# A change to a kernel

A Trainium2 kernel in raw Bass. Each change is traced through the code before it is run; then its result is given, and at the end why.

## The inputs

From the reference program:

~~~python
D_MODEL = 1024
BATCH = 1
SEQ = 256
DEPTH = 1
HEAD_DIM = 64
N_BRANCH = 4
BRANCH_WIDTH = D_MODEL // 2
SWA_HEADS = BRANCH_WIDTH // HEAD_DIM
SWA_KV_HEADS = SWA_HEADS // 4
SWA_WINDOW = 128
SWA_BLOCK = 128
CONV_CH = BRANCH_WIDTH
CONV_WIDTH = 31
FOX_HEADS = BRANCH_WIDTH // HEAD_DIM
FOX_QBLOCK = 128
FOX_FGATE_BIAS = 3.0
MOBA_HEADS = BRANCH_WIDTH // HEAD_DIM
MOBA_BLOCK = 256
MOBA_TOPK = 3
MOBA_QCHUNK = 128
D_FF = 2816
FFN_CONV_WIDTH = 3
REL_BUCKETS = 32
REL_MAX_DIST = 128
N_BIAS_HEADS = SWA_HEADS + MOBA_HEADS
EPS = 1e-6
NEG = -1e30
IN_SIZES = (
    SWA_HEADS * HEAD_DIM, SWA_KV_HEADS * HEAD_DIM, SWA_KV_HEADS * HEAD_DIM,
    2 * CONV_CH,
    FOX_HEADS * HEAD_DIM, FOX_HEADS * HEAD_DIM, FOX_HEADS * HEAD_DIM, FOX_HEADS,
    MOBA_HEADS * HEAD_DIM, MOBA_HEADS * HEAD_DIM, MOBA_HEADS * HEAD_DIM,
    N_BRANCH * D_MODEL,
)
D_IN = sum(IN_SIZES)
IN_SPLITS = tuple(int(s) for s in np.cumsum(IN_SIZES)[:-1])
CHUNK = 64
Q_BLOCK = 128
X_HEADS = 4
def setup_inputs(seed=0):
    out = dict(first_inputs(seed))
    for name, value in second_inputs(seed + 1).items():
        if name != "x":
            out[name + "_2"] = value
    return out
def setup_inputs(seed=0):
    import zlib
    import numpy as np
    out = dict(_drawn_inputs(seed))
    spreads = {}
    factors = {'sinks': 3.907,
     'lambda_k2_2': 3.256,
     'xattn_norm_g_2': 5.12,
     'mem_norm_g_2': 5.295,
     'b_gu_2': 47.185,
     'b_down_2': 54.216,
     'final_norm_g_2': 7.928,
     'ffn_norm_g_2': 6.332,
     'b_router_2': 8.0}
    for name, (base, spread) in spreads.items():
        noise = np.random.default_rng([zlib.crc32(name.encode()), seed]).standard_normal(out[name].shape)
        drawn = base * np.exp(spread * noise) if base else spread * noise
        out[name] = __import__('jax').numpy.asarray(drawn.astype(out[name].dtype))
    for name, factor in factors.items():
        out[name] = (out[name] * factor).astype(out[name].dtype)
    return out
~~~

## The kernel

This version passes the check below. Parts that the changes do not touch are left out, as marked.

~~~python
import math
from contextlib import ExitStack
import concourse.bass as bass
import numpy as np
from concourse import mybir
F32 = mybir.dt.float32
F32R = mybir.dt.float32r
I32 = mybir.dt.int32
ALU = mybir.AluOpType
ACT = mybir.ActivationFunctionType
AX = mybir.AxisListType
P = 128
S = 256
TT = S // P
D = 1024
KT = D // P
BR = D // 2
BT = BR // P
HD = 64
SWA_H, KV_H = 8, 2
SWA_WINDOW = 128
FOX_H = MOBA_H = 8
CONV_W = 31
D_FF = 2816
FT = D_FF // P
BUCKETS, MAX_DIST = 32, 128
BIAS_H = SWA_H + MOBA_H
EPS1, EPS2 = 1e-6, 1e-5
NEG = -1e30
DIFF_H, DIFF_V = 4, 128
CHUNK = 64
ROT, THETA = 16, 500000.0
LAM_INIT = 0.8 - 0.6 * math.exp(-0.3 * 0)
X_H, X_HD = 4, 256
POOL_W = (2, 4, 8, 16)
NE, TOPK = 32, 4
ALPHA, LIMIT = 1.702, 7.0
CAP = 64
OVER = S * TOPK // (CAP + 1)
TOEP = 384
SIZES = dict(qa=512, ka=128, va=128, ub=1024, qc=512, kc=512, vc=512, fc=8, qd=512, kd=512, vd=512, gz=4 * D)
# ... lines 42 to 45 left out
SLOT = 2048
RING = 4
HIGHS = 2
AREAS = 29480
SMALL = 1848
def shape_constants():
# ... lines 52 to 59 left out
    for head in range(P // HD):
# ... lines 61 to 70 left out
    parts["iota2"] = np.tile(np.arange(CAP), (P, 2))
# ... lines 72 to 98 left out
    def __init__(self, handle):
        self.handle, self.count = handle, 0
def tokens(after):
    if isinstance(after, tuple) and after and isinstance(after[0], Signal):
        return [after]
    return [t for a in after for t in tokens(a)]
class Queue:
    def __init__(self, done):
        self.done, self.items, self.seen = done, [], {}
    def waits(self, after):
        need = {}
        for s, v in tokens(after):
            if self.seen.get(s, 0) < v:
                need[s] = max(need.get(s, 0), v)
        self.seen.update(need)
        return [(s.handle, v) for s, v in need.items()]
    def __call__(self, emit, after=()):
        self.done.count += 1
        self.items.append((self.waits(after), emit, self.done.handle, 1))
        return (self.done, self.done.count)
    def matmuls(self, products, after=()):
        for n, (out, lhs, rhs, start, stop, own) in enumerate(products):
            def emit(e, out=out, lhs=lhs, rhs=rhs, start=start, stop=stop):
                return e.matmul(out, lhs, rhs, start=start, stop=stop, skip_group_check=True)
            waits = self.waits([after if n == 0 else (), own])
            last = n == len(products) - 1
            self.items.append((waits, emit, self.done.handle if last else None, 1))
        self.done.count += 1
        return (self.done, self.done.count)
    def transposes(self, pairs, ident, after=()):
        for n, (out, src) in enumerate(pairs):
            def emit(e, out=out, src=src):
                return e.transpose(out, src, ident)
            last = n == len(pairs) - 1
            self.items.append((self.waits(after if n == 0 else ()), emit, self.done.handle if last else None, 1))
        self.done.count += 1
        return (self.done, self.done.count)
    def load(self, signal, transfers, after=()):
        for n, (dst, src) in enumerate(transfers):
            def emit(e, dst=dst, src=src):
                return e.dma_start(dst, src(e) if callable(src) else src)
            self.items.append((self.waits(after if n == 0 else ()), emit, signal.handle, 16))
            signal.count += 16
        return (signal, signal.count)
class Split:
    def __init__(self, hi, lo):
        self.hi, self.lo = hi, lo
    def __getitem__(self, where):
        return Split(self.hi[where], self.lo[where])
def thrice(out, lhs, rhs, start, stop, after):
    return [(out, lhs.hi, rhs.hi, start, False, after), (out, lhs.hi, rhs.lo, False, False, ()),
            (out, lhs.lo, rhs.hi, False, stop, ())]
class Buffer:
    def __init__(self, ap, signal=None):
        self.ap, self.landed, self.free, self.held = ap, signal, [], False
class Pool:
    def __init__(self, buffers):
        self.idle = list(buffers)
    def take(self):
        b = self.idle.pop(0)
        assert not b.held
        b.held = True
        return b
    def release(self, b, readers):
        b.free, b.held = [readers], False
        self.idle.append(b)
def interleave(*stages):
    live = [iter(s) for s in stages]
    while live:
        for s in list(live):
            try:
                next(s)
            except StopIteration:
                live.remove(s)
def hybrid_moe_program(nc, a, out, const_cols):
    ctx = ExitStack()
    with ctx:
        def sem(name):
            return Signal(ctx.enter_context(nc.semaphore(name)))
        byte_at, f32r_areas = {}, {}
        def sb(name, n, parts=P, dt=F32):
            at = -(-nc.sbuf_base // 32) * 32
            t = ctx.enter_context(nc.sbuf_tensor(name, [parts, n], dt))
            byte_at[t.name], f32r_areas[t.name] = at, []
            return t
        def rounded(ap):
            t, n = ap.tensor, ap.shape[1]
            at = ap.offset % t.shape[1]
            over = nc.alloc_sbuf_tensor_at(f"{t.name}_f32r_{len(f32r_areas[t.name])}", [P, n], F32R,
                                           offset=byte_at[t.name] + 4 * at)
            f32r_areas[t.name].insert(0, (at, n, over))
            return ap
        def f32r(ap):
            part, at = divmod(ap.offset, ap.tensor.shape[1])
            first, n, over = next(r for r in f32r_areas[ap.tensor.name] if r[0] <= at < r[0] + r[1])
            return bass.AP(over, part * n + at - first, [[n, ap.ap[0][1]], *ap.ap[1:]])
        n_const = sum(w for _, w in const_cols.values())
        const_sb = sb("const_sb", n_const)
        cols_sb = sb("cols_sb", 4 * P)
# ... lines 198 to 202 left out
        arena = sb("arena", arena_n)
        flag_sb = ctx.enter_context(nc.sbuf_tensor("flag_sb", [P, 32], I32))
        pos_i = ctx.enter_context(nc.sbuf_tensor("pos_i", [P, S], I32))
        bank_t = [ctx.enter_context(nc.psum_tensor(f"bank{i}", [P, 512], F32)) for i in range(8)]
        banks = Pool([Buffer(t) for t in bank_t])
        diag_dram = nc.dram_tensor("diag_dram", (BIAS_H, TOEP), F32).ap()
        def C(name, p0=0, p1=P):
            at, w = const_cols[name]
            return const_sb[p0:p1, at:at + w]
        ident, ones = C("ident"), C("ones")
        pe, act, dve, pool = (Queue(sem(n)) for n in ("pe_done", "act_done", "dve_done", "pool_done"))
        sp = Queue(sem("sp_unused"))
        def fence():
            return [(q.done, q.done.count) for q in (pe, act, dve, pool) if q.done.count]
        def tt(o, x, y, op, after=()):
            return dve(lambda e: e.tensor_tensor(o, x, y, op), after)
        def ts(o, x, s1, op1, s2=None, op2=None, after=()):
            if op2 is None:
                return dve(lambda e: e.tensor_scalar(o, x, s1, None, op1), after)
            return dve(lambda e: e.tensor_scalar(o, x, s1, s2, op1, op2), after)
        def stt(o, x, s, y, op1, op2, after=()):
            return dve(lambda e: e.scalar_tensor_tensor(out=o, in0=x, scalar=s, in1=y, op0=op1, op1=op2), after)
        def af(o, x, f, after=(), **k):
            return act(lambda e: e.activation(o, x, f, **k), after)
        def recip(o, x, after=()):
            return dve(lambda e: e.reciprocal(o, x), after)
        def neg_max(o, x, after=()):
            return dve(lambda e: e.tensor_reduce(o, x, AX.X, ALU.max, negate=True), after)
        def evac(o, x, after, on):
            if on is act:
                return af(o, x, ACT.Copy, after)
            return dve(lambda e: e.tensor_copy(o, x), after)
        free_at = [0]
        def area(n, *dims):
            at = free_at[0]
            free_at[0] += n
            assert free_at[0] <= AREAS, free_at[0]
            return arena[:, at:at + n]
        def tiles(ap, n):
            return ap.rearrange("p (n s) -> p n s", n=n)
        def slot(i):
            return arena[:, AREAS + i * SLOT:AREAS + (i + 1) * SLOT]
        slots = [0]
        def grow(ap, free):
            b = Buffer(rounded(ap), sem(f"slot{slots[0]}_loaded"))
            b.free = free
            slots[0] += 1
            return b
# ... lines 251 to 254 left out
        ahead, depth = {}, [1]
        def split_ahead(q, made, steps):
            place, got = ahead[q][-depth[0]], []
            for n, (emit, after) in enumerate(steps):
                made.count += 1
                q.items.insert(place + n, ([(s.handle, v) for s, v in tokens(after)], emit, made.handle, 1))
                got.append((made, made.count))
            ahead[q] = [ahead[q][1] + len(steps), len(q.items)]
            return got
        def unit(transfers, split=True):
            b = ring.take()
            b.token = sp.load(b.landed, [(v(b.ap), src) for v, src in transfers], after=b.free)
            if split:
                b.high = highs.take()
                parts = [(f32r(b.high.ap[:, c:c + SLOT // 2]), f32r(b.ap[:, c:c + SLOT // 2]), b.ap[:, c:c + SLOT // 2])
                         for c in (0, SLOT // 2)]
                r = split_ahead(act, hi_made, [(lambda e, hi=hi, full=full: e.activation(hi, full, ACT.Copy),
                                                [b.token, b.high.free]) for hi, _, full in parts])
                b.halves = split_ahead(dve, lo_made, [
                    (lambda e, hi=hi, lo=lo, full=full: e.tensor_tensor(lo, full, hi, ALU.subtract), [b.token, rh])
                    for rh, (hi, lo, full) in zip(r, parts)])
            return b
        def weights_of(u, view):
            return Split(view(f32r(u.high.ap)), view(f32r(u.ap)))
        def release_unit(u, readers):
            highs.release(u.high, readers)
            ring.release(u, readers)
        def split_tile(hi, x, after):
            hi, lo = f32r(hi), f32r(x)
            r = af(hi, x, ACT.Copy, after)
            return tt(lo, x, hi, ALU.subtract, [after, r])
        def both(hi, lo):
            return Split(f32r(hi), f32r(lo))
        def columns(w, c0, n=256):
            return unit([(lambda s: s[:, 0:KT * n].rearrange("p (k n) -> p k n", k=KT),
                          w[:, c0:c0 + n].rearrange("(k p) n -> p k n", p=P))])
        def small_load(name, dst, src, queue=act, after=()):
            return queue.load(sem(name), [(dst, src)], after)
        x = tiles(x_sb[:, :], KT)
        h = tiles(rounded(h_sb[:, :]), KT)
        xin = area(2 * D).rearrange("p (t d) -> p t d", t=TT)
        first_cols = 4 * P
        first_loaded = small_load("first_loaded", const_sb[:, 0:first_cols], a["consts"][:, 0:first_cols], queue=sp)
        x_loaded = small_load("x_loaded", xin, a["x"][0].rearrange("(t p) d -> p t d", p=P), queue=sp)
        rest_loaded = small_load("rest_loaded", const_sb[:, first_cols:], a["consts"][:, first_cols:], queue=sp)
        const_loaded = [first_loaded, rest_loaded]
        rows_in = [
            [("ln1_g", a["ln1_g"][0], 8), ("b_gate", a["b_gate"][0], 32), ("conv_b", a["conv_b"][0], 4),
             ("conv_ln_g", a["conv_ln_g"][0], 4), ("conv_ln_b", a["conv_ln_b"][0], 4), ("ln2_g", a["ln2_g"][0], 8),
             ("ffn_b", a["ffn_conv_b"][0], 44), ("final_g", a["final_g"], 8)],
            [("tap0", a["ffn_conv_w"][0, 0], 44), ("tap1", a["ffn_conv_w"][0, 1], 44),
             ("attn_g", a["attn_norm_g_2"][0], 8), ("xattn_g", a["xattn_norm_g_2"][0], 8),
             ("mem_g", a["mem_norm_g_2"][0], 8), ("ffn_g", a["ffn_norm_g_2"][0], 8)],
            [("tap2", a["ffn_conv_w"][0, 2], 44), ("pool_scale", a["pool_scale_2"][0], 4),
             ("subln", a["subln_g_2"][0], 1)],
            [("conv_w", a["conv_w"][0], CONV_W * BT)],
        ]
        rows_sb = area(4 * P)
        col_at, rows_loaded = {}, []
        for t, group in enumerate(rows_in):
            r = 0
            s = sem(f"rows{t}_loaded")
            for name, src, n in group:
                flat = src if len(src.shape) == 1 else src.rearrange("a b -> (a b)")
                token = act.load(s, [(rows_sb[r:r + n, t * P:(t + 1) * P], flat.rearrange("(r p) -> r p", p=P))])
                col_at[name] = t * P + r
                r += n
            rows_loaded.append((token, r))
        def col(name, i=0):
            return cols_sb[:, col_at[name] + i:col_at[name] + i + 1]
        sm_at = [0]
        def small(n, p1=P):
            at = sm_at[0]
            sm_at[0] += -(-n // 8) * 8
            assert sm_at[0] <= SMALL
            return small_sb[0:p1, at:at + n]
        relb = small(BIAS_H, BUCKETS + 1)
        relb_ones = dve(lambda e: e.memset(relb, 1.0))
        relb_loaded = small_load("relb_loaded", relb[0:BUCKETS, :], a["rel_bias"], after=relb_ones)
        bfg = small(1, FOX_H)
        bfg_loaded = small_load("bfg_loaded", bfg, a["b_fgate"][0].rearrange("(h o) -> h o", o=1))
        sinks = small(SWA_H)
        sinks_loaded = small_load("sinks_loaded", sinks, a["sinks"][0:1, :].broadcast_to([P, SWA_H]))
        wfc = rounded(small(KT * FOX_H)).rearrange("p (k n) -> p k n", k=KT)
        w_in = a["w_in"][0]
        wfc_loaded = small_load("wfc_loaded", wfc,
                                w_in[:, OFF["fc"]:OFF["fc"] + FOX_H].rearrange("(k p) n -> p k n", p=P))
        lams = small(4 * HD)
        lam_sem = sem("lam_loaded")
        for i, n in enumerate(("lambda_q1_2", "lambda_k1_2", "lambda_q2_2", "lambda_k2_2")):
            lam_loaded = act.load(lam_sem, [(lams[:, i * HD:(i + 1) * HD], a[n][0:1, :].broadcast_to([P, HD]))])
        wrt = small(KT * NE).rearrange("p (k n) -> p k n", k=KT)
        wrt_loaded = small_load("wrt_loaded", wrt, a["w_router_2"][0].rearrange("(k p) n -> p k n", p=P))
        brt = small(NE)
        brt_loaded = small_load("brt_loaded", brt, a["b_router_2"][0:1, :].broadcast_to([P, NE]))
        pos_loaded = small_load("pos_loaded", pos_i[:, :], a["positions_2"][0:1, :].broadcast_to([P, S]))
        def turn(dst, src, ready):
            got = []
            for k in range(0, KT, 2):
                b = banks.take()
                done = pe.transposes([(b.ap[:, j * S + t * P:j * S + (t + 1) * P], src[:, t, (k + j) * P:(k + j + 1) * P])
                                      for j in range(2) for t in range(TT)], ident, after=[ready, first_loaded, b.free])
                got.append(evac(dst[:, k:k + 2, :], b.ap[:, :].rearrange("p (n s) -> p n s", n=2), done,
                                act if k % 4 else dve))
                banks.release(b, got[-1])
            return [got[k // 2] for k in range(KT)]
        eps_col = {}
        def inverse_root(mean, eps, done, dst):
            r = af(dst, mean, ACT.Sqrt, [done, eps_ready], bias=eps_col[eps])
            return recip(dst, dst, r)
        def sqrt_table():
            return af(spare[0:1, 0:1], ones[0:1, 0:1], ACT.Sqrt, first_loaded)
        rstd_free = [()]
        class Norm:
            def __init__(self, src, gain, eps, dst, dst_free=(), hi=None):
                self.src, self.gain, self.eps, self.dst, self.dst_free, self.hi = src, gain, eps, dst, dst_free, hi
                self.bank, self.squared, self.summed = banks.take(), [], 0
            def squares(self, k, n, ready, on=None):
                o, i = self.dst[:, k:k + n, :], self.src[:, k:k + n, :]
                if on is act or (on is None and (k // n) % 2):
                    r = af(o, i, ACT.Square, [ready, self.dst_free], scale=D ** -0.5)
                else:
                    r = stt(o, i, 1.0 / D, i, ALU.mult, ALU.mult, [ready, self.dst_free])
                self.squared += [r] * n
            def sums(self):
                new = range(self.summed, len(self.squared))
                self.done = pe.matmuls([(self.bank.ap[:, 0:S], ones, self.dst[:, k, :], k == 0, k == KT - 1,
                                         self.squared[k]) for k in new], after=[self.bank.free, first_loaded])
                self.summed = len(self.squared)
            def apply(self, out=None):
                rstd = rstd_sb[:, 0:S]
                root = inverse_root(self.bank.ap[:, 0:S], self.eps, [self.done, rstd_free[0]], rstd)
                banks.release(self.bank, root)
                got, lag, dst, hi = [], 2, self.dst if out is None else out, self.hi
                for k in range(KT + lag):
                    if k < KT:
                        got.append(stt(dst[:, k, :], self.src[:, k, :], col(self.gain, k), rstd, ALU.mult, ALU.mult,
                                       [root, cols_ready]))
                        rstd_free[0] = got[-1]
                    if hi is not None and k >= lag:
                        got[k - lag] = split_tile(hi[:, k - lag, :], dst[:, k - lag, :], [got[k - lag], self.dst_free])
                return got
        def rms(src, ready, gain, eps, dst, dst_free=(), hi=None):
            norm = Norm(src, gain, eps, dst, dst_free, hi)
            for k in range(0, KT, 2):
                norm.squares(k, 2, ready[k:k + 2])
            sqrt_table()
            norm.sums()
            return norm.apply()
        def project(u, act_in, ready, take, n=2):
            w = weights_of(u, lambda s: s.rearrange("p (k n) -> p k n", k=KT))
            b = banks.take()
            prods = []
            for j in range(n):
                for k in range(KT):
                    prods += thrice(b.ap[:, j * S:(j + 1) * S], w[:, k, j * P:(j + 1) * P], act_in[:, k, :],
                                    k == 0, k == KT - 1, [ready[k], u.halves[2 * k // KT]])
            done = pe.matmuls(prods, after=b.free)
            release_unit(u, done)
            banks.release(b, take(b.ap[:, 0:n * S].rearrange("p (n s) -> p n s", n=n), done))
        def project_tokens(u, act_in, ready, take, n=256):
            w = weights_of(u, lambda s: s.rearrange("p (k n) -> p k n", k=KT))
            b = banks.take()
            done = pe.matmuls([m for t in range(TT) for k in range(KT)
                               for m in thrice(b.ap[:, t * n:(t + 1) * n], act_in[:, k, t * P:(t + 1) * P],
                                               w[:, k, :], k == 0, k == KT - 1, [ready[k], u.halves[2 * k // KT]])],
                              after=b.free)
            release_unit(u, done)
            banks.release(b, take(b.ap[:, 0:TT * n].rearrange("p (t n) -> p t n", t=TT), done))
# ... lines 424 to 433 left out
        b = banks.take()
        for t, (token, r) in enumerate(rows_loaded):
            done = pe.transposes([(b.ap[:, t * P:t * P + r], rows_sb[0:r, t * P:(t + 1) * P])], ident[0:r, 0:r],
                                 after=[token, first_loaded])
        cols_ready = []
        for t, (_, r) in enumerate(rows_loaded):
# ... lines 440 to 460 left out
        fox_l, fox_rt = area(2 * S), area(2 * S)
        def fox_pair(rows, head):
            p0 = 32 * (head // 2)
            return rows[p0:p0 + 2, (head % 2) * S:(head % 2 + 1) * S]
        diag_sb = [area(TOEP)[0:n, :] for n in (SWA_H, MOBA_H)]
        b, b2 = banks.take(), banks.take()
# ... lines 467 to 477 left out
        toep_pool = Pool([Buffer(toep_a[:, i * S:(i + 1) * S], sem(f"toep{i}_loaded")) for i in range(8)])
        def toeplitz(head):
            t = toep_pool.take()
            src = bass.AP(diag_dram.tensor, head * TOEP, [[1, P], [1, S]])
            t.token = pool.load(t.landed, [(t.ap, src)], after=[stored, x_ready, t.free])
            return t
        def forget_gate():
# ... lines 485 to 505 left out
            return pool.load(s, [(fox_pair(fox_l, n)[0:1, :], zz[n:n + 1, :]) for n in range(FOX_H)] +
                             [(fox_pair(fox_rt, n)[1:2, :], ez[n:n + 1, :]) for n in range(FOX_H)],
                             after=[r, r2, one, one2])
        def keep(dst, on, scale=None, also=None):
            def take(src, done):
                if scale is not None:
                    r = af(dst, src, ACT.Copy, [done, cut_at], scale=scale) if on is act else \
                        ts(dst, src, scale, ALU.mult, after=[done, cut_at])
                else:
                    r = evac(dst, src, [done, cut_at], on)
                if also is not None:
                    also.append(r)
                return r
            return take
        made = {n: [] for n in ("qa", "ka", "va", "qc", "kc", "vc", "qd", "kd", "vd", "pad", "up", "uq", "uk", "uv")}
# ... lines 521 to 552 left out
        PARTS = (slice(0, 256), slice(256, 384))
# ... lines 554 to 572 left out
        neg_ready = ts(neg_sinks, sinks, -1.0, ALU.mult, after=sinks_loaded)
        def attend(e, ready, values, out_ap, out_free):
            b = banks.take()
            done = pe.transposes([(b.ap[:, 0:128], e.ap[:, 256:384]), (b.ap[:, 128:256], e.ap[:, 0:128]),
                                  (b.ap[:, 256:384], e.ap[:, 128:256])], ident, after=[ready, b.free])
            score_pool.release(e, done)
            p = prob_pool.take()
            got = evac(p.ap, b.ap[:, 0:384], [done, p.free, cut_at], act)
            banks.release(b, got)
            yield
            done = pe.matmuls([(out_ap, values(0), p.ap[:, 0:256], True, False, ()),
                               (out_ap[:, 128:256], values(1), p.ap[:, 256:384], False, True, ())],
                              after=[got, out_free])
            prob_pool.release(p, done)
            yield done
        def normalize(e, r, sm):
            for i, c in enumerate(PARTS):
                r = ts(e.ap[:, c], e.ap[:, c], sm[:, i:i + 1], ALU.mult, after=r)
            return r
        def head_scores(bank, q, k, extra, after):
            prods = []
            for c, qs, ks, hs in ((PARTS[0], slice(128, 256), slice(0, 256), slice(0, 256)),
                                  (PARTS[1], slice(0, 128), slice(0, 128), slice(128, 256))):
                prods.append((bank.ap[:, c], q[:, qs], k[:, ks], True, False, ()))
                for n, (l, r) in enumerate(extra(qs, ks, hs)):
                    prods.append((bank.ap[:, c], l, r, False, n == len(extra(qs, ks, hs)) - 1, ()))
            return pe.matmuls(prods, after=[bank.free, after])
# ... lines 600 to 647 left out
        PAD = CONV_W - 1
# ... lines 649 to 657 left out
                def take(src, done):
                    t = tanh_pool.take()
                    r = af(t.ap, src[:, 1, :], ACT.Tanh, [done, t.free, cut_at], scale=0.5)
                    r = stt(glu[:, c, PAD:PAD + S], t.ap, 1.0, src[:, 0, :], ALU.add, ALU.mult, [r, zero])
                    tanh_pool.release(t, r)
                    made["pad"].append(r)
                    return r
# ... lines 665 to 705 left out
        def gates():
            for i in range(16):
                def take(src, done):
                    for j in range(2):
                        r = af(gate[:, 2 * i + j, :], src[:, j, :], ACT.Tanh, [done, half_ready, cut_at],
                               bias=half_b[:, 2 * i + j:2 * i + j + 1], scale=0.5)
                        gate_ready[2 * i + j] = r
                    return r
                project(columns(w_in, OFF["gz"] + i * 256), hs, h_ready, take)
                yield
# ... lines 716 to 731 left out
        def split_branch(n):
            hi, full = yt_hi[:, BT * n:BT * (n + 1), :], yt[:, BT * n:BT * (n + 1), :]
            hi, lo = f32r(hi), f32r(full)
            r = af(hi, full, ACT.Copy, [y_ready[BT * n:BT * (n + 1)], att_end])
            r = pool(lambda e: e.tensor_tensor(lo, full, hi, ALU.subtract), r)
            y_ready[BT * n:BT * (n + 1)] = [r] * BT
# ... lines 738 to 809 left out
        def add_residual(w, src, ready, norm, scale=None):
            got = []
            for i in range(4):
                def take(ps, done):
                    xs = x[:, 2 * i:2 * i + 2, :]
                    if scale is None:
                        r = tt(xs, ps, xs, ALU.add, done)
                    else:
                        r = stt(xs, ps, scale, xs, ALU.mult, ALU.add, done)
                    got.extend([r, r])
                    return r
# ... lines 821 to 847 left out
        r = af(lamv[:, 0:2], lamv[:, 0:2], ACT.Exp, r)
        r = tt(lamv[:, 2:3], lamv[:, 0:1], lamv[:, 1:2], ALU.subtract, r)
        lam_ready = ts(lamv[:, 2:3], lamv[:, 2:3], LAM_INIT, ALU.add, after=r)
        sine, cosine, turns, posf = (arena[:, i * S:(i + 1) * S] for i in range(4))
# ... lines 852 to 862 left out
        rc = af(cosine, posf, ACT.Sin, r, scale=0.5)
        rc = tt(cosine, cosine, cosine, ALU.mult, rc)
        rot_ready = [rs, ts(cosine, cosine, -2.0, ALU.mult, 1.0, ALU.add, after=rc)]
        convolved = []
        def ff_product(i, t, tv, ready):
            q = th_pool.take()
            r = af(q.ap, tv[:, 0, :], ACT.Tanh, [ready, q.free, ff_start], scale=0.5)
            r = stt(q.ap, q.ap, 1.0, tv[:, 0, :], ALU.add, ALU.mult, r)
            r = tt(ff[:, i, :], q.ap, tv[:, 1, :], ALU.mult, r)
            th_pool.release(q, r)
            uf_pool.release(t, r)
            full, hi, lo = ff[:, i, :], ffs.hi[:, i, :], ffs.lo[:, i, :]
            r = pool(lambda e: e.tensor_copy(hi, full), [r, ff_start])
            ff_ready[i] = pool(lambda e: e.tensor_tensor(lo, full, hi, ALU.subtract), r)
        w_up = a["w_up"][0]
        depth[0] = 2
        for i in range(FT):
# ... lines 880 to 882 left out
            def take(src, done):
                t = uf_pool.take()
                tv = t.ap.rearrange("p (n s) -> p n s", n=2)
                for j in range(2):
                    f = j * FT + i
                    r0 = af(tv[:, j, :], src[:, j, :], ACT.Identity, [done, t.free, ff_start, cols_ready],
                            bias=col("ffn_b", f), scale=col("tap2", f))
                r = r0
                for lag, tap in ((1, "tap1"), (2, "tap0")):
                    for j in range(2):
                        f = j * FT + i
                        r = stt(tv[:, j, lag:S], src[:, j, 0:S - lag], col(tap, f), tv[:, j, lag:S], ALU.mult, ALU.add, r)
                convolved.append((i, t, tv, r))
                return r
            project(u, hs, h_ready, take)
            if i:
                ff_product(*convolved[i - 1])
# ... lines 900 to 924 left out
        x_ready = norm.apply(out=x)
        next(memory)
        block2 = fence()
        norm = Norm(x, "attn_g", EPS2, h, block2, h_hi)
# ... lines 929 to 931 left out
        norm.sums()
        next(memory)
        h_ready = norm.apply()
        gate0 = free_at[0] = qkv0 - 32 * S
        up, uq, uk = (tiles(area(BT * S), BT) for _ in range(3))
        uv = area(TT * BR).rearrange("p (t n) -> p t n", t=TT)
        mix, mix_hi = (tiles(rounded(area(KT * S)), KT) for _ in range(2))
        score_pool = Pool([Buffer(area(384)) for _ in range(4)])
# ... lines 940 to 943 left out
        assert free_at[0] <= AREAS - 5 * SLOT
        w_in2 = a["w_in_2"][0]
        def rotate(dst, i, ready):
            b = banks.take()
            done = pe.matmuls([(b.ap[:, 0:S], C("rot"), dst[:, i, :], True, True, ready)], after=b.free)
            r1 = tt(dst[:, i, :], dst[:, i, :], cosine, ALU.mult, [done, rot_ready])
            t = rot_tmp.take()
            r2 = tt(t.ap, b.ap[:, 0:S], sine, ALU.mult, [done, rot_ready, t.free])
            banks.release(b, r2)
            r = tt(dst[:, i, :], dst[:, i, :], t.ap, ALU.add, [r1, r2])
            rot_tmp.release(t, r)
            return r
        rot_tmp = Pool([Buffer(arena[:, (4 + i) * S:(5 + i) * S]) for i in range(2)])
        rotated = {"uq": [()] * BT, "uk": [()] * BT}
        for i in range(2):
            project(columns(w_in2, BR + i * 256), hs, h_ready,
                    keep(uq[:, 2 * i:2 * i + 2, :], act, HD ** -0.5, made["uq"]))
            project(columns(w_in2, 2 * BR + i * 256), hs, h_ready,
                    keep(uk[:, 2 * i:2 * i + 2, :], dve, None, made["uk"]))
            if i:
                next(memory)
            for j in range(2 * i, 2 * i + 2):
                rotated["uq"][j] = rotate(uq, j, made["uq"][i])
                rotated["uk"][j] = rotate(uk, j, made["uk"][i])
        def values_and_pool():
            for i in range(2):
                project_tokens(columns(w_in2, 3 * BR + i * 256), h_in, in_ready,
                               keep(uv[:, :, i * 256:(i + 1) * 256], act, None, made["uv"]))
                yield
            for i in range(2):
                project(columns(w_in2, i * 256), h_in, in_ready, keep(up[:, 2 * i:2 * i + 2, :], act, None, made["up"]))
                yield
            yield from pooling()
        h_in, in_ready = hs, h_ready
        mix_ready = [()] * KT
        def pooling():
            M = 16
            two = [arena[:, 6 * S + i * (M + S):6 * S + (i + 1) * (M + S)] for i in range(2)]
            wp = unit([(lambda s: s[:, 0:BT * P].rearrange("p (g n) -> p g n", g=BT),
                        a["w_pool_2"][0].rearrange("g p n -> p g n"))], split=False)
            wpv = wp.ap[:, 0:BT * P].rearrange("p (g n) -> p g n", g=BT)
            zero = [dve(lambda e, t=t: e.memset(t[:, 0:M], 0.0), block2) for t in two]
            b = None
            r = ()
            for g, win in enumerate(POOL_W):
                u = up[:, g, :]
                r = dve(lambda e, u=u: e.tensor_copy(two[0][:, M:M + S], u), [made["up"], zero, r])
                cur = 0
                for i in range(g + 1):
                    s, d = two[cur], two[1 - cur]
                    r = tt(d[:, M:M + S], s[:, M:M + S], s[:, M - 2 ** i:M - 2 ** i + S], ALU.add, r)
                    cur = 1 - cur
                s, d = two[cur], two[1 - cur]
                r = stt(d[:, M:M + S], s[:, M:M + S], 1.0 / win, u, ALU.mult, ALU.subtract, r)
                r = tt(d[:, M:2 * M], s[:, M:2 * M], C("invc")[:, g * M:(g + 1) * M], ALU.mult, r)
                r = tt(d[:, M:2 * M], d[:, M:2 * M], u[:, 0:M], ALU.subtract, r)
                b = banks.take()
                done = pe.matmuls([(b.ap[:, 0:S], wpv[:, g, :], d[:, M:M + S], True, True, ())],
                                  after=[r, b.free, wp.token])
                r = ts(mix[:, g, :], b.ap[:, 0:S], col("pool_scale", g), ALU.mult, after=[done, block2])
                banks.release(b, r)
                mix_ready[g] = split_tile(mix_hi[:, g, :], mix[:, g, :], [r, block2])
                yield
            ring.release(wp, done)
        def diff(heads):
            for head in heads:
                maps = []
                for m in range(2):
                    stat, bank = stats.take(), banks.take()
                    rows = slice(m * HD, (m + 1) * HD)
                    done = head_scores(bank, uq[rows, head, :], uk[rows, head, :],
                                       lambda qs, ks, hs: [(ident, C("chunk1")[:, hs])],
                                       [rotated["uq"][head], rotated["uk"][head]])
                    e, r, sm = softmax(bank, done, stat)
                    maps.append((e, r, sm, stat))
                (e0, r0, s0, st0), (e1, r1, s1, st1) = maps
                r = ts(s1, s1, lamv[:, 2:3], ALU.mult, after=[r1, lam_ready])
                for i, c in enumerate(PARTS):
                    r = ts(e1.ap[:, c], e1.ap[:, c], s1[:, i:i + 1], ALU.mult, after=r)
                    r = stt(e0.ap[:, c], e0.ap[:, c], s0[:, i:i + 1], e1.ap[:, c], ALU.mult, ALU.subtract, [r, r0])
                stats.release(st0, r)
                stats.release(st1, r)
                score_pool.release(e1, r)
                yield
                ob = banks.take()
                for step in attend(e0, [r, made["uv"]], lambda kb: uv[:, kb, head * P:(head + 1) * P],
                                   ob.ap[:, 0:S], ob.free):
                    if step is None:
                        yield
                    else:
                        done = step
                o = mix[:, BT + head, :]
                r = evac(o, ob.ap[:, 0:S], [done, block2], dve)
                banks.release(ob, r)
                t = rot_tmp.take()
                r2 = af(t.ap, o, ACT.Square, [r, t.free], scale=DIFF_V ** -0.5)
                b = banks.take()
                done = pe.matmuls([(b.ap[:, 0:S], ones, t.ap, True, True, ())], after=[r2, b.free])
                root = inverse_root(b.ap[:, 0:S], EPS2, done, t.ap)
                banks.release(b, root)
                r = stt(o, o, col("subln"), t.ap, ALU.mult, ALU.mult, root)
                r = ts(o, o, 1.0 - LAM_INIT, ALU.mult, after=r)
                mix_ready[BT + head] = split_tile(mix_hi[:, BT + head, :], o, [r, block2])
                rot_tmp.release(t, r)
                yield
        interleave(values_and_pool(), diff((0, 2)), diff((1, 3)))
        norm = Norm(x, "xattn_g", EPS2, h, fence(), h_hi)
        x_ready = add_residual(a["w_out_2"][0], both(mix_hi, mix), mix_ready, norm)
        h_ready = norm.apply()
        for _ in range(2):
            next(memory)
        cq, co = memt, mix
        cq_ready, co_ready = [], [()] * KT
        before = fence()
        cut_at = before
        for i in range(4):
            project(columns(a["w_cq_2"][0], i * 256), hs, h_ready,
                    keep(cq[:, 2 * i:2 * i + 2, :], act, X_HD ** -0.5, cq_ready))
        wide = [Buffer(arena[:, gate0 + i * 512:gate0 + (i + 1) * 512]) for i in range(4)]
        es, ps = Pool(wide[0:2]), Pool(wide[2:4])
        def cross(heads):
            for head in heads:
                stat, bank, e = stats.take(), banks.take(), es.take()
                prods = []
                for t in range(TT):
                    for d in range(2):
                        f = 2 * head + d
                        prods.append((bank.ap[:, t * S:(t + 1) * S], cq[:, f, t * P:(t + 1) * P], ck[:, f, :],
                                      d == 0, d == 1, ()))
# ... lines 1073 to 1082 left out
                stats.release(stat, r)
                yield
                b = banks.take()
                done = pe.transposes([(b.ap[:, kb * S + t * P:kb * S + (t + 1) * P],
                                       e.ap[:, t * S + kb * P:t * S + (kb + 1) * P])
                                      for kb in range(2) for t in range(TT)], ident, after=[r, b.free])
                es.release(e, done)
                p = ps.take()
                got = evac(p.ap, b.ap[:, :], [done, p.free, before], act)
                banks.release(b, got)
                yield
                ob = banks.take()
                done = pe.matmuls([(ob.ap[:, d * S:(d + 1) * S], cv[:, kb, head * X_HD + d * P:head * X_HD + (d + 1) * P],
                                    p.ap[:, kb * S:(kb + 1) * S], kb == 0, kb == 1, ())
                                   for d in range(2) for kb in range(2)], after=[got, ob.free, cv_ready])
                ps.release(p, done)
                r = evac(co[:, 2 * head:2 * head + 2, :], ob.ap[:, :].rearrange("p (n s) -> p n s", n=2), [done, before], dve)
                banks.release(ob, r)
                r = split_tile(mix_hi[:, 2 * head:2 * head + 2, :], co[:, 2 * head:2 * head + 2, :], [r, before])
                co_ready[2 * head] = co_ready[2 * head + 1] = r
                yield
        interleave(memory, cross((0, 2)), cross((1, 3)))
        for m in (memx_a, memn_a):
# ... lines 1106 to 1116 left out
        x_tok = area(TT * D).rearrange("p (t d) -> p t d", t=TT)
        def turn_back(dst, src, ready):
            got = []
            for t in range(TT):
                for q in range(2):
                    b = banks.take()
                    done = pe.transposes([(b.ap[:, j * P:(j + 1) * P], src[:, 4 * q + j, t * P:(t + 1) * P])
                                          for j in range(4)], ident, after=[ready, b.free])
                    got.append(evac(dst[:, t, q * 512:(q + 1) * 512], b.ap[:, :], [done, moe0], act))
                    banks.release(b, got[-1])
            return got
        htok_ready = turn_back(h_tok, h, h_ready)
        xtok_ready = turn_back(x_tok, x, x_ready)
        def expert_table(n=NE):
            return area(TT * n).rearrange("p (t n) -> p t n", t=TT)
# ... lines 1132 to 1134 left out
        scal = area(16)
        r = tt(logit, b.ap[:, 0:TT * NE].rearrange("p (t n) -> p t n", t=TT),
               brt.rearrange("p (o n) -> p o n", o=1).broadcast_to([P, TT, NE]), ALU.add, [done, brt_loaded, moe0])
        banks.release(b, r)
        for t in range(TT):
            r0 = dve(lambda e, t=t: e.max(top8[:, t, :], logit[:, t, :]), r)
        r = r0
        def spread(columns):
            return columns.broadcast_to([P, TT, NE])
        per_token = scal[:, 0:3 * TT].rearrange("p (n t o) -> p n t o", n=3, o=1)
        left, shift, total = (per_token[:, n, :, :] for n in range(3))
        least = spread(top8[:, :, TOPK - 1:TOPK])
        shifted = tt(shift_x, logit, spread(top8[:, :, 0:1]), ALU.subtract, r)
        ex = af(gates_x, shift_x, ACT.Exp, shifted)
        r = tt(mask, logit, least, ALU.is_gt, r)
        rt = tt(tmp, logit, least, ALU.is_equal, r)
        r = dve(lambda e: e.tensor_reduce(left, mask, AX.X, ALU.add), r)
# ... lines 1152 to 1207 left out
        def expert_weights(src_gu, src_dn):
            gu = [unit([(lambda s: s, src_gu(k))], split=False) for k in range(KT)]
            dn = [unit([(lambda s: s.rearrange("p (k n) -> p k n", k=2), src_dn(k))], split=False) for k in range(KT // 2)]
            return gu, dn
# ... lines 1212 to 1276 left out
            def scatter():
                fin = pe.matmuls([(y_acc[2 * t + c].ap[:, :], st.ap[c * CAP:(c + 1) * CAP, t * P:(t + 1) * P],
                                   y.ap[c * CAP:(c + 1) * CAP, :], False, last, ()) for t in range(TT) for c in range(2)],
                                 after=[r, st_ready])
                yb_p.release(y, fin)
                seT_p.release(st, fin)
                return fin
            return result, scatter
        def pick_expert(e):
            return pick(lambda t: pos_x[:, t, e:e + 1], lambda t: gates_x[:, t, e:e + 1], [pos_ready, gates_ready])
# ... lines 1287 to 1291 left out
            def between(e=e):
                if scatter is not None:
                    scatter()
                else:
                    pe.matmuls([(y_acc[2 * t + c].ap[:, :], gates_e[:, t * P:(t + 1) * P],
                                 bdn[:, c * 512:(c + 1) * 512], True, False, ()) for t in range(TT) for c in range(2)],
                               after=[ge_ready, bdn_loaded, [y.free for y in y_acc]])
                return pick_expert(e + 1) if e + 1 < NE else None
# ... lines 1300 to 1307 left out
        T = tbl[:, 0:64].rearrange("p (t n) -> p t n", t=TT)
# ... lines 1309 to 1343 left out
            def own(e, n=n):
                if n not in owner_of:
                    owner_of[n] = e.value_load(flag_sb[0:1, 1 + n:2 + n], min_val=0, max_val=NE - 1)
                return owner_of[n]
# ... lines 1348 to 1388 left out
        def _(e):
            run(e, sp.items)
        @block.gpsimd
        def _(e):
            run(e, pool.items)
        @block.scalar
        def _(e):
            run(e, act.items)
        @block.tensor
        def _(e):
            run(e, pe.items)
        @block.vector
        def _(e):
            run(e, dve.items)
INPUTS = ["x", "ln1_g", "w_in", "b_gate", "b_fgate", "sinks", "conv_w", "conv_b", "conv_ln_g", "conv_ln_b", "w_br",
# ... lines 1404 to 1408 left out
def kernel(**inputs):
# ... lines 1410 to 1416 left out
    a = {name[3:]: nc.dram_tensor(name, v.shape, mybir.dt.from_np(v.dtype), kind="ExternalInput").ap()
         for name, v in arrays.items()}
    out = nc.dram_tensor("out", (1, S, D), F32, kind="ExternalOutput").ap()
# ... lines 1420 to 1423 left out
~~~

## The check

Each version is built for the chip and then run in the instruction-level simulator with its race detector on. The run must end, and the outputs must be finite and agree with the reference within bounds. A version can fail by a data race, a semaphore race, a deadlock, NaN or inf, wrong values, a read of memory that it has not written, or a refusal by the build. The simulator fills memory that was never written with NaN and refuses most reads of bytes that still belong to an earlier tile. The race detector takes semaphore waits and drains, with what follows from them, as order. Queue order serves between TensorE's matmuls and transposes, except in the row-tile case below; on another engine it does not order a compute instruction's write after an earlier compute instruction's read, whatever the distance. It also counts as data races, when nothing orders them, two engines on one PSUM bank and 32-partition quadrant, reads included; two matmuls from different row tiles of one tiling mode into one bank and quadrant; and two Pool instructions in which different Q7 cores both read or both write the same 16 partitions, the cores being counted from each operand's start partition. A wait on an engine's compute instruction covers its earlier compute instructions. Most reads of SBUF or PSUM bytes last written under another tensor's name are refused, padding included.

## Change 1, to the kernel above

~~~diff
--- before.py
+++ after.py
@@ -288,7 +288,7 @@
         def columns(w, c0, n=256):
             return unit([(lambda s: s[:, 0:KT * n].rearrange("p (k n) -> p k n", k=KT),
                           w[:, c0:c0 + n].rearrange("(k p) n -> p k n", p=P))])
-        def small_load(name, dst, src, queue=act, after=()):
+        def small_load(name, dst, src, queue=pool, after=()):
             return queue.load(sem(name), [(dst, src)], after)
         x = tiles(x_sb[:, :], KT)
         h = tiles(rounded(h_sb[:, :]), KT)
@@ -316,7 +316,7 @@
             s = sem(f"rows{t}_loaded")
             for name, src, n in group:
                 flat = src if len(src.shape) == 1 else src.rearrange("a b -> (a b)")
-                token = act.load(s, [(rows_sb[r:r + n, t * P:(t + 1) * P], flat.rearrange("(r p) -> r p", p=P))])
+                token = pool.load(s, [(rows_sb[r:r + n, t * P:(t + 1) * P], flat.rearrange("(r p) -> r p", p=P))])
                 col_at[name] = t * P + r
                 r += n
             rows_loaded.append((token, r))
@@ -342,7 +342,7 @@
         lams = small(4 * HD)
         lam_sem = sem("lam_loaded")
         for i, n in enumerate(("lambda_q1_2", "lambda_k1_2", "lambda_q2_2", "lambda_k2_2")):
-            lam_loaded = act.load(lam_sem, [(lams[:, i * HD:(i + 1) * HD], a[n][0:1, :].broadcast_to([P, HD]))])
+            lam_loaded = pool.load(lam_sem, [(lams[:, i * HD:(i + 1) * HD], a[n][0:1, :].broadcast_to([P, HD]))])
         wrt = small(KT * NE).rearrange("p (k n) -> p k n", k=KT)
         wrt_loaded = small_load("wrt_loaded", wrt, a["w_router_2"][0].rearrange("(k p) n -> p k n", p=P))
         brt = small(NE)
@@ -966,14 +966,20 @@
                 rotated["uq"][j] = rotate(uq, j, made["uq"][i])
                 rotated["uk"][j] = rotate(uk, j, made["uk"][i])
         def values_and_pool():
-            for i in range(2):
+            def values(i):
                 project_tokens(columns(w_in2, 3 * BR + i * 256), h_in, in_ready,
                                keep(uv[:, :, i * 256:(i + 1) * 256], act, None, made["uv"]))
-                yield
+            values(0)
+            yield
             for i in range(2):
                 project(columns(w_in2, i * 256), h_in, in_ready, keep(up[:, 2 * i:2 * i + 2, :], act, None, made["up"]))
-                yield
-            yield from pooling()
+            pools = pooling()
+            next(pools)
+            yield
+            values(1)
+            next(pools)
+            yield
+            yield from pools
         h_in, in_ready = hs, h_ready
         mix_ready = [()] * KT
         def pooling():
@@ -983,15 +989,16 @@
                         a["w_pool_2"][0].rearrange("g p n -> p g n"))], split=False)
             wpv = wp.ap[:, 0:BT * P].rearrange("p (g n) -> p g n", g=BT)
             zero = [dve(lambda e, t=t: e.memset(t[:, 0:M], 0.0), block2) for t in two]
-            b = None
+            def gp(o, x, y, op, after):
+                return pool(lambda e: e.tensor_tensor(o, x, y, op), after)
             r = ()
             for g, win in enumerate(POOL_W):
                 u = up[:, g, :]
-                r = dve(lambda e, u=u: e.tensor_copy(two[0][:, M:M + S], u), [made["up"], zero, r])
+                r = pool(lambda e, u=u: e.tensor_copy(two[0][:, M:M + S], u), [made["up"], zero, r])
                 cur = 0
                 for i in range(g + 1):
                     s, d = two[cur], two[1 - cur]
-                    r = tt(d[:, M:M + S], s[:, M:M + S], s[:, M - 2 ** i:M - 2 ** i + S], ALU.add, r)
+                    r = gp(d[:, M:M + S], s[:, M:M + S], s[:, M - 2 ** i:M - 2 ** i + S], ALU.add, r)
                     cur = 1 - cur
                 s, d = two[cur], two[1 - cur]
                 r = stt(d[:, M:M + S], s[:, M:M + S], 1.0 / win, u, ALU.mult, ALU.subtract, r)
@@ -1026,7 +1033,7 @@
                 score_pool.release(e1, r)
                 yield
                 ob = banks.take()
-                for step in attend(e0, [r, made["uv"]], lambda kb: uv[:, kb, head * P:(head + 1) * P],
+                for step in attend(e0, [r, made["uv"][head // 2]], lambda kb: uv[:, kb, head * P:(head + 1) * P],
                                    ob.ap[:, 0:S], ob.free):
                     if step is None:
                         yield
~~~

### Trace

1. Hunks, in order.
   - `small_load` defaults to `queue=pool`: relb, bfg, sinks, wfc, wrt, brt, pos and any unprinted callers.
   - The `rows{t}_loaded` loads into `rows_sb` move to `pool.load`.
   - The four `lam_loaded` loads into `lams` move to `pool.load`.
   - `values_and_pool`: the order becomes values(0), up 0, up 1, pooling g=0, values(1), g=1, g=2, g=3. This touches ring slots, highs, banks, `uv`, `up`.
   - `pooling`: the copy into `two[0]` and the window adds go from DVE to Pool; `b = None` goes.
   - `diff`: the wait becomes `made["uv"][head // 2]`.

2. Do the moved loads keep their semaphores sound? Each `small_load` still has its own `sem(name)`. Group 0 of the rows issues 8 DMAs on `rows0_loaded`, and its only token kept is the last, 128. The lam group reaches 4*16 = 64, again waited only at the total. The Trainium skill's DMA page warns that an intermediate count says nothing when DMAs share a semaphore; only full totals are used, so these waits stay exact.

3. Are the destinations written safely from the new queue? Only relb has an earlier writer, `relb_ones`, and `after=relb_ones` becomes a real wait of Pool on dve_done. That memset has no wait, so Pool is not stuck. The rest are first writes of fresh `small_sb`, `rows_sb` and `pos_i` areas. No dtype cast or transpose occurs in the printed transfers, and plain DMAs from GpSimd are legal.

4. Might a load have leaned on waits seen by the Act queue? `Queue.waits` works from the `seen` map of its own queue, so an explicit token not yet seen by Pool is emitted. Unprinted callers, such as the one behind `bdn_loaded`, have their `after` in omitted lines; these decide nothing here.

5. Descriptor volume on Pool: wfc is 128*8 = 1024 runs of 32 bytes, wrt 1024 runs of 128 bytes, the row loads at most 124 runs each. The ring carveout is 16 KiB per partition over 16 partitions per ring, so at 16 bytes each of these is far below it.

6. Does head 2 or 3 index a missing `made["uv"]` entry? `interleave` by rounds:
   - Round 1: values(0) appends entry 0; heads 0 and 1 make scores.
   - Round 2: up 0, up 1, g=0; heads 0 and 1 enter `attend` with entry 0.
   - Round 3: values(1) appends entry 1, g=1; heads 0 and 1 do their value matmuls.
   - Round 4: g=2; heads 2 and 3 make scores.
   - Round 5: g=3; heads 2 and 3 enter `attend` with index 1, which exists.
   
   The `keep` closure appends one token per `project_tokens`, so there are exactly two.

7. Does the narrower wait cover the bytes read? Heads 0 and 1 read `uv[:, kb, head * P:(head + 1) * P]`, columns 0..255, written by values(0). Heads 2 and 3 read 256..511, written by values(1). `ready` goes into the PE transposes, ahead of the value matmuls on the in-order PE queue. values(1) writes 256..511 in round 3 while heads 0 and 1 read 0..255: disjoint bytes.

8. Are the inputs of values(1) still alive? `hs` stays until the `xattn_g` norm, whose `dst_free` is a later `fence()`. `mix` and `mix_hi` are separate areas from `h`, so g=0 does not touch it.

9. Ring and holds. Call the slot of values(0) A; up 0 takes B, up 1 C, wp D. wp is held while values(1) takes another slot. One held slot leaves others idle, and no empty take occurs. D goes back to the idle list when `ring.release(wp, done)` runs in round 6.

10. Could `split_ahead` put a split of values(1) before something it needs? Its high buffer is that of up 0, two split units back. With depth 2 the insertion place is the queue length when up 0 was created; with depth 1, when up 1 was. The split waits for up 0's matmuls, which need up 0's own splits (placed earlier) and bank evacuations emitted before up 0. Its load follows the wp load on sp, and that waits for older matmuls. No edge points past the insertion place. wp uses `split=False`, so it moves no place.

11. The following units: the first residual unit takes the high of up 1; its place is at up 1's creation or later. The second takes the high of values(1), at values(1)'s creation or later; values(1)'s matmuls sit behind PE items of rounds 1 and 2, all fed by instructions emitted before that place, including the new Pool adds of g=0. The fourth's place is at the second residual unit or later, after pooling. No cycle forms.

12. Pool arithmetic: operands `two`, `up` are SBUF float32, partitions 0..127, so GpSimd legality holds and no PSUM is touched. Both buffers and `up` are written and read under the name `arena`. The PSUM reader, `ts(mix...)`, stays on DVE.

13. First trip, g=0: the copy to `two[0][:, 16:272]` waits `made["up"]`, both memsets, and nothing else. The memsets wait `block2`, so older users of that region are ordered through dve_done. The add reads `two[0][:, 15:271]`, including the zero column, and waits the copy. DVE `stt` waits the add.

14. Middle trip, g=1: the copy overwrites `two[0]`, which DVE read as `s` at g=0. Does anything order this? `r` is the `ts` into `mix`, waiting the PE matmul, which waited the DVE chain; the copy waits that `r`. The two adds ping-pong with `r` carried each time, so Pool write after Pool read has a semaphore; here the partitions also match core by core.

15. Last trip, g=3: four adds, ending in `two[0]`; offsets 1, 2, 4, 8 keep reads at or above column 8, inside the zeroed 0..15. The corrections write only columns 16..31 on DVE, leaving the zeros intact. `stt` writes `two[1]`, last read by an add already waited on. Same fp32 sums as before.

16. Later reuse of `up`: `wide` starts at `gate0`, over `up`. `before = fence()` includes the pool count, and the last Pool read of `up` also precedes the `ts` chain. Some writers in `cross` are left out; the final pooling matmul chain and the fence are printed.

17. Banks: two `ob` banks are held across yields; projections and pooling release theirs within a step. The moved projection adds no long hold.

18. Weighing: no fault follows from the printed lines. The riskiest new access is the Pool copy over `two[0]` after DVE and PE reads; `[made["up"], zero, r]` closes it. The residue is unprinted `small_load` callers. The forecast is that the version will pass.

Verdict before the run: it passes the check (chance of passing: 86 in 100).

### Result

The version passed the check.

## Why change 1 passed

A near version failed with a data race:

~~~text
RaceCondition: Single-core race (core 0)
READ(arena) without proper synchronization with prior op WRITE(arena) which is Activation instruction #478, but this READ is only synchronized with Activation instructions through #477.
Prior Instruction I-3660 : ACT Activation wait:S[pe_done]>=209 out=[dt.float32@arena_set+9728:[[43816, 128], [512, 2], [1, 256]]] in=[dt.float32@bank7_set:[[512, 128], [1, 512]], 0, 1, 0] func=ActivationFunctionType.Copy  update:S[act_done]++1
[cut]
~~~

From that version to this one:

~~~diff
--- before.py
+++ after.py
@@ -967,13 +967,17 @@
                 rotated["uk"][j] = rotate(uk, j, made["uk"][i])
         def values_and_pool():
+            def values(i):
+                project_tokens(columns(w_in2, 3 * BR + i * 256), h_in, in_ready,
+                               keep(uv[:, :, i * 256:(i + 1) * 256], act, None, made["uv"]))
+            values(0)
+            yield
             for i in range(2):
                 project(columns(w_in2, i * 256), h_in, in_ready, keep(up[:, 2 * i:2 * i + 2, :], act, None, made["up"]))
-                yield
             pools = pooling()
-            for i in range(2):
-                project_tokens(columns(w_in2, 3 * BR + i * 256), h_in, in_ready,
-                               keep(uv[:, :, i * 256:(i + 1) * 256], act, None, made["uv"]))
-                next(pools)
-                yield
+            next(pools)
+            yield
+            values(1)
+            next(pools)
+            yield
             yield from pools
         h_in, in_ready = hs, h_ready
@@ -1030,5 +1034,5 @@
                 yield
                 ob = banks.take()
-                for step in attend(e0, [r, made["uv"]], lambda kb: uv[:, kb, head * P:(head + 1) * P],
+                for step in attend(e0, [r, made["uv"][head // 2]], lambda kb: uv[:, kb, head * P:(head + 1) * P],
                                    ob.ap[:, 0:S], ob.free):
                     if step is None:
~~~

The easiest place to break was the value matmul in `attend`, which reads `uv`. Its `after=[got, out_free]` does not name the write of `uv`; that wait sits on the earlier transposes, through `ready`. From the code, `tokens` flattens a list when the instruction is emitted, so an empty `made["uv"]` yields no wait and no error.

In the near version rounds one and two made only `up`. Heads 0 and 1 emitted their transposes in round two with `made["uv"]` empty. Round three then emitted the Copy into `uv`, and the heads' value matmuls after it. They carried only `got`, an older Act instruction, and `out_free`, the bank's earlier release. The message fits: #478 is a Copy of a whole bank into `arena` as `[512, 2], [1, 256]`, the shape of `uv[:, :, i * 256:(i + 1) * 256]`, and the read is ordered only through #477. The reader is cut off; it is likely a value matmul.

Here `values(0)` precedes the first yield, so entry 0 exists in round two. `values(1)` runs in round three, and heads 2 and 3 ask for `made["uv"][head // 2]`, entry 1, in round five. Their columns 256..511 come from `values(1)`; heads 0 and 1 read only 0..255. The PE transposes hold that wait ahead of the value matmuls.

On a chip. No chip run of this version is shown, and a pass in the simulator leaves that open.

The trace in hindsight. Steps 6 and 7 decided it: the rounds place entry 0 before round two and entry 1 before round five, and the column ranges match. Recounted, both hold. They did not state the sharper hazard, that an empty list silently drops the wait, and step 18 ranked the Pool copy as riskiest.

Step 14 is false in "which DVE read as `s` at g=0": after one add `cur` is 1, so `s` is `two[1]`, while `two[0]` is `d`, written by `stt`, corrected by DVE and read by the matmul. The carried `r` still covers this.

Step 4 and the writers in step 16 rested on left-out lines; step 11 partly so, through `add_residual`. For the checker, the pass settles the unprinted `small_load` callers and the ring order.

To carry over. When interleaved generators are reordered and a wait comes from a list that other stages fill, count the rounds to confirm that the needed entry exists when the waiting instruction is emitted; here an empty list gives no wait.
